# A change to a kernel

A Trainium2 kernel in raw Bass. Each change is traced through the code before it is run; then its result is given, and at the end why.

## The inputs

From the reference program:

~~~python
D_MODEL = 1024
BATCH = 1
SEQ = 1024
DEPTH = 1
CTX_LEN = 256
GRID_W = 64
CHUNK = 64
EPS = 1e-6
GLA_HEADS = 4
GLA_DK = 64
GLA_DV = 128
GLA_INNER = GLA_HEADS * GLA_DV
GLA_RANK = 16
GLA_GATE_NORM = 16.0
SSD_HEADS = 8
SSD_P = 64
SSD_N = 64
SSD_GROUPS = 2
SSD_INNER = SSD_HEADS * SSD_P
SSD_CONV_DIM = SSD_INNER + 2 * SSD_GROUPS * SSD_N
CONV_K = 3
D_MIX = GLA_INNER + SSD_INNER
D_FF = -(-8 * D_MODEL // (3 * 256)) * 256
PROJ_SIZES = (GLA_HEADS * GLA_DK, GLA_HEADS * GLA_DK, GLA_INNER, GLA_INNER, 2 * GLA_RANK,
              SSD_INNER, SSD_CONV_DIM, 2 * SSD_HEADS)
D_IN_PROJ = sum(PROJ_SIZES)
PROJ_SPLITS = tuple(int(s) for s in np.cumsum(PROJ_SIZES)[:-1])
DEPTH_2 = 2
N_META = 16
POOL_WIDTH = D_MODEL // 2
POOL_WINDOWS = (2, 4, 8, 16)
POOL_GROUPS = len(POOL_WINDOWS)
POOL_GROUP_DIM = POOL_WIDTH // POOL_GROUPS
N_HEADS = 8
QK_NOPE_DIM = 64
QK_ROPE_DIM = 32
QK_HEAD_DIM = QK_NOPE_DIM + QK_ROPE_DIM
V_HEAD_DIM = 64
MLA_WIDTH = N_HEADS * V_HEAD_DIM
def setup_inputs(seed=0):
    out = dict(first_inputs(seed))
    for name, value in second_inputs(seed + 1).items():
        if name != "x":
            out[name + "_2"] = value
    return out
def setup_inputs(seed=0):
    import zlib
    import numpy as np
    out = dict(_drawn_inputs(seed))
    spreads = {}
    factors = {'ctx': 2.94,
     'c_ctx': 4.583,
     'conv_b': 5.998,
     'gla_bg_f': 3.611,
     'gla_bg_b': 3.731,
     'meta_tokens_2': 6.7,
     'norm_gain_2': 8.0,
     'pool_scale_2': 8.0,
     'q_a_norm_gain_2': 8.0,
     'kv_a_norm_gain_2': 8.0,
     'w_q_b_2': 3.538,
     'q_norm_gain_2': 8.0,
     'k_norm_gain_2': 8.0}
    for name, (base, spread) in spreads.items():
        noise = np.random.default_rng([zlib.crc32(name.encode()), seed]).standard_normal(out[name].shape)
        drawn = base * np.exp(spread * noise) if base else spread * noise
        out[name] = __import__('jax').numpy.asarray(drawn.astype(out[name].dtype))
    for name, factor in factors.items():
        out[name] = (out[name] * factor).astype(out[name].dtype)
    return out
~~~

## The kernel

This version passes the check below. Parts that the changes do not touch are left out, as marked.

~~~python
import concourse.bass as bass
from concourse import mybir
from contextlib import ExitStack
ALU = mybir.AluOpType
ACT = mybir.ActivationFunctionType
AX = mybir.AxisListType
F32 = mybir.dt.float32
F32R = mybir.dt.float32r
BF16 = mybir.dt.bfloat16
I32 = mybir.dt.int32
NCTX, NLAT, NT = 256, 1024, 1280
NM = 16
# ... lines 13 to 49 left out
CONSTS = ("ident", "ones", "le", "ge", "gt", "lt", "negS", "negT")
# ... lines 51 to 61 left out
for _name, _w in (("dtb", 16), ("alog", 16), ("dskip", 8), ("ssdn", 512), ("qk_0", 192), ("qk_1", 192),
# ... lines 63 to 67 left out
class Count:
    complete = False
    def __init__(self, sem):
        self.sem, self.n, self.at, self.said = sem, 0, {}, set()
    def up(self, *step, by=1):
        self.n += by
        if step:
            self.mark(*step)
        return self.sem, by
    def mark(self, *step):
        assert step not in self.said, step
        self.said.add(step)
        self.at[step] = self.n
    def __getitem__(self, step):
        step = step if isinstance(step, tuple) else (step,)
        return self.sem, self.at[step] if Count.complete else self.at.get(step, 1)
# ... lines 84 to 90 left out
        self.engine, self.ins = engine, ins
    def then_inc(self, sem, by):
        if self.ins is not None:
            self.ins.then_inc(sem, by)
        self.engine.last = (sem, self.engine.raised.get(sem.num, 0) + by)
        self.engine.raised[sem.num] = self.engine.last[1]
class Engine:
    def __init__(self, e=None):
        self.e, self.seen, self.raised, self.last = e, {}, {}, None
    def wait_ge(self, sem, v):
        if v > self.seen.get(sem.num, 0):
            self.seen[sem.num] = v
            if self.e is not None:
                self.e.wait_ge(sem, v)
# ... lines 105 to 108 left out
    def matmul(self, out, w, x, start, stop):
        return Issued(self, self.e and self.e.matmul(out, w, x, start=start, stop=stop, skip_group_check=True))
    def transpose(self, out, a, ident):
        return Issued(self, self.e and self.e.transpose(out, a, ident))
    def activation(self, out, a, func, scale=1.0, bias=None):
        e = self.own()
        if bias is None:
            return Issued(self, e and e.activation(out, a, func, scale=scale))
        return Issued(self, e and e.activation(out, a, func, bias=bias, scale=scale))
# ... lines 118 to 123 left out
    def tensor_copy(self, out, a):
        e = self.own()
        return Issued(self, e and e.tensor_copy(out, a))
    def tensor_tensor(self, out, a, b, op):
        e = self.own()
        return Issued(self, e and e.tensor_tensor(out, a, b, op))
    def tensor_scalar(self, out, a, s1, s2, op0, op1=None):
# ... lines 131 to 133 left out
        return Issued(self, e and e.tensor_scalar(out, a, s1, s2, op0, op1))
    def scalar_tensor_tensor(self, out, a, s, b, op0, op1):
        e = self.own()
        return Issued(self, e and e.scalar_tensor_tensor(out, a, s, b, op0, op1))
# ... lines 138 to 153 left out
    def dma_start(self, out, in_):
        return IssuedDma(self.e and self.e.dma_start(out, in_))
class IssuedDma:
    def __init__(self, ins):
        self.ins = ins
    def then_inc(self, sem, by):
        if self.ins is not None:
            self.ins.then_inc(sem, by)
# ... lines 162 to 183 left out
        self.seq, self.half, self.by, self.last, self.count = [], [], {}, {}, 0
# ... lines 185 to 197 left out
        self.by[u] = (count, step)
# ... lines 199 to 231 left out
def act_weights(e, W, upto):
    while W.hi_u <= min(upto, len(W.seq) - 1):
        u = W.hi_u
        W.hi_u += 1
        if W.seq[u][2]:
            continue
# ... lines 238 to 242 left out
def dve_weights(e, W, upto):
    while W.lo_u <= min(upto, len(W.seq) - 1):
        u = W.lo_u
        W.lo_u += 1
        if W.seq[u][2]:
            if W.seq[u][0] == "wm" and W.seq[u][1] >= 16:
                W.rows(e, W.seq[u][1])
            continue
# ... lines 251 to 257 left out
def pe_gemm(e, W, bank, psum, key, name, units, rhs, nch, N, done, count, M=128):
# ... lines 259 to 284 left out
def stages(n, s):
    for i in range(n + s - 1):
        for k in range(s):
            if 0 <= i - k < n:
                yield k, i - k, i
# ... lines 290 to 297 left out
def mixer(K):
    nc, I, W, bank, psum, C, R, P = K.nc, K.I, K.W, K.bank, K.psum, K.C, K.R, K.P
    mod, aff, idb, eps = K.mod, K.aff, K.idb, K.eps
    EPSC, ONEC = eps[:, 0:1], eps[:, 1:2]
    RS, ZS, YS = K.RS, K.ZS, K.YS
    smod, sproj, sssd, sgla = K.smod, K.sproj, K.sssd, K.sgla
    SIZE = 40362
    with ExitStack() as fk:
        mx = fk.enter_context(nc.sbuf_tensor("mixer", [128, SIZE], F32))
    with ExitStack() as fk:
        fk.enter_context(nc.sbuf_tensor("below_halves", [128, 23312], F32))
        hh = fk.enter_context(nc.sbuf_tensor("hh", [128, 8, 512], F32R))
        hl = fk.enter_context(nc.sbuf_tensor("hl", [128, 8, 512], F32R))
    with ExitStack() as fk:
        fk.enter_context(nc.sbuf_tensor("below_junk", [128, 14608], F32))
        junk = fk.enter_context(nc.sbuf_tensor("junk", [128, 1024], BF16))
    hold = K.hold[:, :, :].rearrange("p a b -> p (a b)")
    stage = K.W.S[:, :, :].rearrange("p a b -> p (a b)")
    def cut(x, off, shape):
        n = 1
        for d_ in shape:
            n *= d_
        x = x[:, off:off + n]
        if len(shape) == 2:
            return x.rearrange("p (a b) -> p a b", b=shape[1])
        if len(shape) == 3:
            return x.rearrange("p (a b c) -> p a b c", b=shape[1], c=shape[2])
        if len(shape) == 4:
            return x.rearrange("p (a b c d) -> p a b c d", b=shape[1], c=shape[2], d=shape[3])
        return x
    def at(off, *shape):
        return cut(mx, off, shape)
    def rb(r, kt, N):
        return r[:, None, :].broadcast_to([128, kt, N])
    cst1, row1 = at(0, 6, 128), at(768, ROW1)
    C.update({n: cst1[:, i, :] for i, n in enumerate(CONSTS[2:])})
    R.update({n: row1[:, a:b] for n, (a, b) in ROWS.items() if b <= ROW1})
    kT, qT, vt = at(1320, 2, NT), at(3880, 2, NLAT), at(5928, 10, 512)
    cbuf2 = at(1320, 1024)
    cbuf = at(13584, 1024)
    xin, tmp, rsd, ev = at(15120, 8, 512), at(19216, 8, 512), at(31504, 512), at(32016, 2, 512)
    xpx, xpc, ld = at(33040, 4, 18 * 66), at(37792, 5, 258), mx[0:64, 39082:39082 + NT]
    xbc, dtk = at(11048, 2, 18 * 66), at(13424, 10, 16)
    xtk = at(13584, 10, 512)
    dA, dx, al, ecf = at(18704, 10, 16), at(18864, 160), at(19024, 16), at(19040, 10, 16)
# ... lines 343 to 355 stand in the diff
    cq, yg = at(19240, 2, NLAT), at(27872, 4, NLAT)
    consts, cload, cload2, xd = K.sig("consts"), K.sig("cload"), K.sig("cload2"), K.sig("x_in")
    evd = [K.sig(f"silu_out{i}") for i in range(2)]
    zd = [K.sig(f"z_in{i}") for i in range(3)]
    ogd = [K.sig(f"ossd_out{i}") for i in range(2)]
    gin, gin2 = K.sig("gate_weights"), K.sig("levels_in")
    rd = [K.sig(f"r_in{i}") for i in range(2)]
    ygd = K.sig("ogla_out")
    K.mix_out = ((ogd[0], 6), (ogd[1], 7), (ygd, "all"))
# ... lines 365 to 368 left out
    def sp_mod(e):
        c0 = ROWS["c"][0]
        e.dma_start(cbuf2[:, :], I["row"][:, c0 + 1024:c0 + 2048].broadcast_to([128, 1024])).then_inc(
            *cload.up("ctx", by=16))
        e.dma_start(cbuf[:, :], I["row"][:, c0:c0 + 1024].broadcast_to([128, 1024])).then_inc(*cload2.up("lat", by=16))
    def act_consts(e):
        cst = I["cst"].rearrange("p (a b) -> p a b", b=128)
        c0 = ROWS["c"][0]
        e.dma_start(K.cst[:, :, :], cst[:, 0:2, :]).then_inc(*consts.up(by=16))
        e.dma_start(K.par[:, :], I["par"]).then_inc(*consts.up(by=16))
        e.dma_start(cst1[:, :, :], cst[:, 2:len(CONSTS), :]).then_inc(*consts.up(by=16))
        e.dma_start(row1[:, :], I["row"][:, 0:ROW1].broadcast_to([128, ROW1])).then_inc(*consts.up(by=16))
        e.dma_start(K.row[:, :], I["row"][:, ROW1:c0].broadcast_to([128, c0 - ROW1])).then_inc(
            *consts.up("all", by=16))
    def pool_mod(e):
        G = smod.pool
        e.memset(eps[:, 0:1], 1e-6).then_inc(*G.up())
        e.memset(eps[:, 1:2], 1.0).then_inc(*G.up("eps"))
        e.memset(xbc[:, :, :], 0.0).then_inc(*G.up())
        e.memset(xpx[:, :, :], 0.0).then_inc(*G.up())
        e.memset(xpc[:, :, :], 0.0).then_inc(*G.up())
        e.memset(ld[32:64, :], 1.0).then_inc(*G.up("zero"))
    def act_mod(e):
        A = smod.act
# ... lines 393 to 407 left out
    def dve_mod(e, beside):
        D = smod.dve
# ... lines 410 to 413 left out
        e.tensor_copy(idb[:, 0, :], C["ident"]).then_inc(*D.up())
        e.tensor_copy(idb[:, 1, :], C["negS"]).then_inc(*D.up())
        e.tensor_copy(idb[:, 2, :], C["negT"]).then_inc(*D.up("idb"))
# ... lines 417 to 457 left out
    def pe_root(e, ch):
# ... lines 459 to 463 left out
        e.matmul(psum[:, b, 0:N], C["ones"], tmp[:, 0, 0:N], True, True).then_inc(*sproj.pe.up("root", ch))
    def pe_steps(e, kk):
        T, A, D = sssd.pe, sssd.act, sssd.dve
        if kk == 0:
# ... lines 468 to 471 left out
            for t in range(10):
                ins = e.transpose(psum[:, b, t * 16:t * 16 + 16], ld[32:48, t * 128:(t + 1) * 128],
                                  C["ident"][32:48, 32:48])
            ins.then_inc(*T.up("dt"))
        if kk == 2:
# ... lines 477 to 480 left out
            for d in range(2):
                a_ = dA[:, :, d * 8:d * 8 + 8]
                e.matmul(psum[:, b, d * 80:d * 80 + 80], C["le" if d == 0 else "ge"], a_, True, True)
                e.matmul(psum[:, b, 160 + d * 80:240 + d * 80], C["gt" if d == 0 else "lt"], a_, True, True)
                ins = e.matmul(psum[:, b, 320 + d * 80:400 + d * 80], C["ones"], a_, True, True)
            ins.then_inc(*T.up("cums"))
    def act_steps(e, kk):
        T, A, D = sssd.pe, sssd.act, sssd.dve
        w0 = dx.rearrange("p (a b) -> p a b", b=16)
        if kk == 0:
            e.wait_ge(*D["dt0"])
            e.activation(w0, dtk, ACT.Abs).then_inc(*A.up())
            e.activation(w0, w0, ACT.Exp, scale=-1.0).then_inc(*A.up())
            e.activation(al, R["alog"], ACT.Exp).then_inc(*A.up())
            e.activation(w0, w0, ACT.Ln, bias=ONEC).then_inc(*A.up("sp"))
        if kk == 2:
            e.wait_ge(*T["cums"])
            v = psum[:, bank.of["cums"], :].rearrange("p (a b) -> p a b", b=8)
            for d in range(2):
                s8 = slice(d * 8, d * 8 + 8)
                e.activation(ecf[:, :, s8], v[:, d * 10:d * 10 + 10, :], ACT.Exp).then_inc(*A.up())
                e.activation(wsf[:, :, s8], v[:, 20 + d * 10:30 + d * 10, :], ACT.Exp).then_inc(*A.up())
                e.activation(eto[:, :, s8], v[:, 40 + d * 10:50 + d * 10, :], ACT.Exp).then_inc(*A.up())
            A.mark("eto")
    def dve_steps(e, kk):
        T, A, D = sssd.pe, sssd.act, sssd.dve
        w0 = dx.rearrange("p (a b) -> p a b", b=16)
        if kk == 0:
# ... lines 509 to 511 left out
            e.tensor_tensor(dtk, psum[:, bank.of["dt"], 0:160].rearrange("p (a b) -> p a b", b=16),
                            R["dtb"][:, None, :].broadcast_to([128, 10, 16]), ALU.add).then_inc(*D.up("dt0"))
        if kk == 1:
            e.wait_ge(*A["sp"])
            e.scalar_tensor_tensor(dtk, dtk, 0.0, w0, ALU.max, ALU.add).then_inc(*D.up())
            e.scalar_tensor_tensor(dA, dtk, -1.0, al[:, None, :].broadcast_to([128, 10, 16]), ALU.mult,
                                   ALU.mult).then_inc(*D.up("dA"))
        if kk == 3:
            e.wait_ge(*A["eto"])
            e.tensor_tensor(wsf, wsf, dtk, ALU.mult).then_inc(*D.up())
# ... lines 522 to 526 left out
        T, D, A = sproj.pe, sproj.dve, sproj.act
# ... lines 528 to 574 left out
    def act_proj(e):
        T, D, A, G = sproj.pe, sproj.dve, sproj.act, sproj.pool
        def step(s):
# ... lines 578 to 600 left out
            elif what[:3] == "aff":
                k = int(what[3])
                a, b = (aff[:, 0, :], mod[:, 0:8]) if ch else (aff[:, 1, :], mod[:, 48:56])
                e.wait_ge(*D["mul", ch, k // 4])
# ... lines 605 to 666 left out
    def dve_proj(e):
        T, D, A = sproj.pe, sproj.dve, sproj.act
        def step(s):
# ... lines 670 to 710 left out
            elif what[:3] == "mul":
# ... lines 712 to 714 left out
                e.tensor_tensor(x[:, ks], xin[:, ks, 0:N], rb(rsd[:, 0:N], 4, N), ALU.mult).then_inc(
                    *D.up("mul", ch, h))
# ... lines 717 to 744 left out
    def pool_proj(e):
        T, D, A, G = sproj.pe, sproj.dve, sproj.act, sproj.pool
        ring = 0
        def load(ch):
            src, s0, N, base = chunks[ch]
            if ch:
                e.wait_ge(*D["mul", ch - 1, 1])
            e.dma_start(xin[:, :, 0:N], I[src].rearrange("(k p) t -> p k t", p=128)[:, :, s0:s0 + N]).then_inc(
                *xd.up(ch, by=16))
        load(0)
        for ch, (src, s0, N, base) in enumerate(chunks):
            if ch == 0:
# ... lines 757 to 762 stand in the diff
                    e.dma_start(RS[:, m, s0:s0 + 512], ev[:, ring % 2, :]).then_inc(*evd[ring % 2].up(ring, by=16))
                    ring += 1
                for t in range(4):
# ... lines 766 to 769 left out
        G.mark("end")
# ... lines 771 to 775 left out
    def B8(a):
        return a[:, None, :].broadcast_to([128, 8, 128])
    def HB(a, n_):
# ... lines 779 to 787 stand in the diff
        for t in range(*BATCH[b]):
            k, free = bank.take(("g", t), D, "gtk", t, among=HIGH)
            for f in free:
                e.wait_ge(*f)
            e.wait_ge(*gin["wga"])
            e.matmul(psum[:, k, :], ld[:, t * 128:(t + 1) * 128], wga, True, True).then_inc(*T.up("g", t))
    def pe_sums(e, b):
        T, A, D = sgla.pe, sgla.act, sgla.dve
        for t in range(*BATCH[b]):
            k, free = bank.take(("cum", t), A, "cum", t, among=HIGH)
            for f in free:
                e.wait_ge(*f)
# ... lines 800 to 806 stand in the diff
        e.wait_ge(*sproj.act["end"])
        def turn(t):
            b, free = bank.take(("xt", t), A, "xt", t, among=LOW)
            for f in free:
                e.wait_ge(*f)
            for m in range(4):
                ins = e.transpose(psum[:, b, m * 128:(m + 1) * 128], xsrc(m, t), C["ident"])
# ... lines 814 to 820 stand in the diff
            for t in range(t0, t1):
                ins = e.transpose(psum[:, b, (t - t0) * 128:(t - t0 + 1) * 128], xsrc(4, t), C["ident"])
            ins.then_inc(*T.up("bt", t0))
        turn(TURNS[2])
        turn(TURNS[3])
        for s, n, r in stages(18, 2):
            if s == 0:
                t = STATES[n][2]
                b, free = bank.take(("st", n), D, "st", n, among=LOW)
                for f in free:
                    e.wait_ge(*f)
                e.wait_ge(*D["xw", n])
                for g in range(2):
# ... lines 834 to 850 stand in the diff
                b2, free = bank.take(("in", j), D, "in", j, n=2, among=(2, 3))
                for f in free:
                    e.wait_ge(*f)
# ... lines 854 to 863 left out
                e.wait_ge(*D["E2", j])
                for h in range(8):
                    hs = slice(h * 64, h * 64 + 64)
                    ins = e.matmul(psum[:, b, hs], Eb[:, s3, h, :], xtk[:, t, hs], True, True)
                ins.then_inc(*T.up("y", j))
            j = r
            if j < 8:
# ... lines 871 to 874 left out
                for d in range(2):
                    e.wait_ge(*D["rf", j, d])
                    for g in range(2):
# ... lines 878 to 883 stand in the diff
                for g in range(2):
                    gs = slice(g * 64, g * 64 + 64)
                    ins = e.matmul(psum[:, b + g, 0:128], xbc[gs, 0, js], xbc[gs, 1, js], True, True)
# ... lines 887 to 893 stand in the diff
                e.wait_ge(*D["ys", j])
                for m in range(4):
                    ms = slice(m * 128, (m + 1) * 128)
                    ins = e.transpose(psum[:, b, ms], ys[:, j % 3, ms], C["ident"])
                ins.then_inc(*T.up("T", j))
        T.mark("end")
    def act_gates(e, b):
        T, A, D = sgla.pe, sgla.act, sgla.dve
        t0, t1 = BATCH[b]
        w = cum[:, :, t0 * 128:t1 * 128]
        for t in range(t0, t1):
            e.wait_ge(*T["g", t])
            e.activation(cum[:, :, t * 128:(t + 1) * 128],
                         psum[:, bank.of["g", t], :].rearrange("p (x i) -> p x i", i=128), ACT.Abs).then_inc(*A.up())
        e.activation(w, w, ACT.Exp, scale=-1.0).then_inc(*A.up())
        e.activation(w, w, ACT.Ln, bias=ONEC).then_inc(*A.up("ln", b))
        for t in range(t0, t1):
            e.wait_ge(*T["cum", t])
            e.activation(cum[:, :, t * 128:(t + 1) * 128],
                         psum[:, bank.of["cum", t], :].rearrange("p (x i) -> p x i", i=128), ACT.Copy,
                         scale=1.0 / 16).then_inc(*A.up("cum", t))
    def act_ssd(e):
        T, A, D, G = sssd.pe, sssd.act, sssd.dve, sssd.pool
        sproj.all_end(e)
# ... lines 918 to 929 stand in the diff
                t = j + 2
                if j:
                    e.wait_ge(*G["dtm", j - 1])
                for h in range(8):
                    e.activation(dt1[:, h, :], C["ge"], ACT.Copy, scale=dtk[:, t, 8 + h:9 + h]).then_inc(*A.up())
                A.mark("dt1", j)
# ... lines 936 to 939 left out
                e.activation(Eb[:, j % 3], psum[:, b:b + 2, :].rearrange("p a (b c) -> p (a b) c", c=128),
                             ACT.Exp).then_inc(*A.up("Eb", j))
            j = r - 2
            if 0 <= j < 8:
# ... lines 944 to 946 left out
                    gs = slice(g * 256, g * 256 + 256)
                    e.square_sum(yb[:, 0, gs], ys[:, s3, gs], sm[:, s3, g:g + 1]).then_inc(*A.up())
                A.mark("sq", j)
# ... lines 950 to 956 stand in the diff
                e.copy(og[:, j % 2], psum[:, bank.of["T", j], :]).then_inc(*A.up("og", j))
        A.mark("end")
    def dve_gates(e, b):
# ... lines 960 to 974 stand in the diff
        cur = {}
        for s, n, r in stages(18, 2):
            i, d, t = STATES[n]
            if s == 0:
# ... lines 979 to 981 left out
                e.tensor_tensor(xw[:, n % 3, :].rearrange("p (h x) -> p h x", x=64),
                                xtk[:, t, :].rearrange("p (h x) -> p h x", x=64),
                                wsf[:, t, d * 8:d * 8 + 8, None].broadcast_to([128, 8, 64]), ALU.mult).then_inc(
                    *D.up("xw", n))
                continue
# ... lines 987 to 990 left out
            else:
                e.wait_ge(*D["st", n - 2])
                e.tensor_tensor(dst.rearrange("p (h x) -> p h x", x=64), cur[d].rearrange("p (h x) -> p h x", x=64),
                                et2[:, t, d, :, None].broadcast_to([128, 4, 64]), ALU.mult).then_inc(*D.up())
# ... lines 995 to 1014 stand in the diff
                    if j:
# ... lines 1016 to 1021 stand in the diff
                e.wait_ge(*T["bc", j])
                e.wait_ge(*A["Eb", j])
                for g in range(2):
# ... lines 1025 to 1029 left out
                e.wait_ge(*G["dtm", j])
                e.tensor_tensor(Eb[:, s3], Eb[:, s3], dtm[:, j % 2], ALU.mult).then_inc(*D.up("E2", j))
# ... lines 1032 to 1048 left out
            if 0 <= j < 8:
# ... lines 1050 to 1052 left out
                for g in range(2):
                    gs = slice(g * 256, g * 256 + 256)
                    e.scalar_tensor_tensor(ys[:, s3, gs], ys[:, s3, gs], sm[:, s3, 2 + g:3 + g], R["ssdn"][:, gs],
# ... lines 1056 to 1059 left out
            if 0 <= j < 8:
# ... lines 1061 to 1065 left out
                e.wait_ge(*G["yb1", j])
                e.tensor_tensor(y0, y0, yb[:, 1, :], ALU.add).then_inc(*D.up("y3", j))
                e.wait_ge(*zd[s3][j])
                e.tensor_tensor(y0, y0, zt[:, s3, :], ALU.mult).then_inc(*D.up("z", j))
        D.mark("end")
    cur_g = {}
    def pool_ssd(e):
# ... lines 1073 to 1102 stand in the diff
        stored_rz(e)
        e.wait_ge(*sssd.pe["states"])
        e.wait_ge(*D["st", 17])
        for j in range(8):
            if j >= 3:
# ... lines 1108 to 1114 stand in the diff
            if k == 1:
                b, free = bank.take(("kT", i), A, "kdt", i, among=(5,))
                for f in free:
                    e.wait_ge(*f)
                e.wait_ge(*D["kd", i])
                for d in range(2):
                    for f in range(2):
                        ins = e.transpose(psum[:, b, (2 * d + f) * 128:(2 * d + f + 1) * 128], kd[:, i % 2, d, f, :],
                                          C["ident"])
# ... lines 1124 to 1138 left out
    def act_states(e, r):
        T, A, D = sgla.pe, sgla.act, sgla.dve
        for k, i in state_pairs(r):
            if k == 0:
                if i >= 2:
                    e.wait_ge(*T["kT", i - 2])
                for d in range(2):
                    t = ORD[d][i]
                    for f in range(2):
# ... lines 1148 to 1160 stand in the diff
        for k, i in state_pairs(r):
            if k == 0:
                e.wait_ge(*A["kd", i])
                for d in range(2):
                    t = ORD[d][i]
# ... lines 1166 to 1172 stand in the diff
                    for d in range(2):
                        e.tensor_copy(sg0[:, d], psum[:, b, d * 256:d * 256 + 256].rearrange(
                            "p (f x) -> p f x", x=128)).then_inc(*D.up())
                        cur[d] = sg0[:, d]
                else:
                    e.wait_ge(*D["st", i - 1])
                    for d in range(2):
                        dst = SG[:, d, :, (i - 1) if d == 0 else (8 - i), :]
                        t = ORD[d][i]
                        for f in range(2):
                            o = (2 * d + f) * 128
                            e.scalar_tensor_tensor(dst[:, f, :], cur[d][:, f, :], esc[:, d * 2 + f, t:t + 1],
# ... lines 1185 to 1191 left out
    def two_pipes():
        for s, n, r in stages(4, 3):
            yield s + 1, n
        for s, n, r in stages(28, 4):
# ... lines 1196 to 1201 left out
    def pe_gla(e):
        T, A, D, G = sgla.pe, sgla.act, sgla.dve, sgla.pool
        for c, last in ((sssd.pe, "end"), (sssd.act, "end")):
            e.wait_ge(*c[last])
        T.mark("states")
        for s, n in two_pipes():
            if s == 2:
# ... lines 1209 to 1212 left out
                if Bs:
                    qs, ks = qe[:, sl_, 0, :], qe[:, sl_, 1, :]
                    e.wait_ge(*G["qs", n])
# ... lines 1216 to 1236 left out
        for s, n, r in stages(8, 2):
            if s == 0:
# ... lines 1239 to 1242 left out
                e.matmul(psum[:, b, :], C["ones"], dd[:, n % 2, 0, :], True, True).then_inc(*T.up("hn", n))
        T.mark("end")
    def act_gla(e):
        T, A, D, G = sgla.pe, sgla.act, sgla.dve, sgla.pool
        for s, n in two_pipes():
            if s == 0:
                e.wait_ge(*D["dd", n])
                e.activation(dd[:, n % 2], dd[:, n % 2], ACT.Exp).then_inc(*A.up("dd", n))
        lat = slice(256, NT)
        e.wait_ge(*T["lv", 31])
        for d, dst in ((0, qf_), (1, cq[:, :, :])):
            e.activation(dst, cum[:, d * 2:d * 2 + 2, lat], ACT.Exp).then_inc(*A.up("q", d))
# ... lines 1255 to 1259 left out
        for s, n, r in stages(8, 2):
# ... lines 1261 to 1270 left out
    def dve_gla(e):
        T, A, D, G = sgla.pe, sgla.act, sgla.dve, sgla.pool
# ... lines 1273 to 1275 left out
        for s, n in two_pipes():
            sl_, lo, f, Bs, q4, ql, kl = level_in(n)
            if s == 0:
# ... lines 1279 to 1281 left out
                cfv, cbv = w(cum[:, f, 256 + lo:768 + lo]), w(cum[:, 2 + f, 256 + lo:768 + lo])
# ... lines 1283 to 1285 left out
                if n >= 6:
                    e.wait_ge(*G["qs", n - 2])
# ... lines 1288 to 1297 left out
            elif s == 3:
# ... lines 1299 to 1302 left out
                if Bs == 0:
                    e.tensor_tensor(dst, pv, C["eye2"][:, None, None, :].broadcast_to([128, 2, 4, 128]),
                                    ALU.mult).then_inc(*D.up("lv", n))
                else:
                    mk = C[f"m{Bs}"].bitcast(I32)[:, None, None, :].broadcast_to([128, 2, 4, 128])
# ... lines 1308 to 1311 left out
        for s, n, r in stages(8, 2):
# ... lines 1313 to 1325 left out
    def pool_gla(e):
        T, A, D, G = sgla.pe, sgla.act, sgla.dve, sgla.pool
        for s, n in two_pipes():
            sl_, lo, f, Bs, q4, ql, kl = level_in(n)
            if s == 1 and Bs:
# ... lines 1331 to 1333 left out
                e.tensor_tensor(qe[:, sl_, 0, :], dd[:, sl_, 0, :], ql, ALU.mult).then_inc(*G.up("qs", n))
        G.mark("end")
        e.wait_ge(*D["hn", 7])
        e.dma_start(YS[:, 0:4, :], yg[:, :, :]).then_inc(*ygd.up("all", by=16))
    def sp_gla(e):
        D = sgla.dve
        e.wait_ge(*sgla.pe["st", 8])
        sp_weights(e, W, W.last["tok", 2, 1, 3] + W.NS)
        e.wait_ge(*sgla.pe["lv", 31])
        e.wait_ge(*sgla.act["q", 1])
# ... lines 1344 to 1373 left out
    def __init__(self, key, st, x, N, A, dst, sq4, rs, ready, nch=1, have=False, kt=8, dim=1024, free=(),
                 late=(), by_two=None):
        self.by_two = by_two
        self.key, self.st, self.x, self.N, self.A, self.dst, self.sq4, self.rs = key, st, x, N, A, dst, sq4, rs
# ... lines 1378 to 1389 left out
    T, A, D = n.st.pe, n.st.act, n.st.dve
# ... lines 1391 to 1399 left out
    T, A, D = n.st.pe, n.st.act, n.st.dve
# ... lines 1401 to 1414 left out
    T, A, D = n.st.pe, n.st.act, n.st.dve
# ... lines 1416 to 1442 left out
    A = h.st.act
# ... lines 1444 to 1450 left out
    A, D = h.st.act, h.st.dve
# ... lines 1452 to 1469 left out
def blocks(K):
    nc, I, W, bank, psum, C, R, P = K.nc, K.I, K.W, K.bank, K.psum, K.C, K.R, K.P
    mod, aff, cosn, eps = K.mod, K.aff, K.cosn, K.eps
    EPSC = eps[:, 0:1]
    XR, YS, OUT = K.XR, K.YS, K.OUT
# ... lines 1475 to 1499 left out
    XT = I["xT"].rearrange("(k p) t -> p k t", p=128)
# ... lines 1501 to 1504 left out
        return n, n.steps() + [("add", (key, ch, dst, n), k) for k in range(8)] + [("store", (key, ch), 0)]
# ... lines 1506 to 1560 left out
    def step_of(q, e):
        def run(s):
            what, n, k = s
            if what in ("sq", "root", "rec", "sc"):
                if q == "pe" and what == "root":
                    pe_norm(e, n, bank, psum, C["ones"])
# ... lines 1567 to 1583 left out
                e.tensor_tensor(dst[:, k], xc[:, k], yc[ch][:, k], ALU.add).then_inc(*D.up("add", (key, ch), k))
# ... lines 1585 to 1608 left out
        T, A, D = sout.pe, sout.act, sout.dve
# ... lines 1610 to 1627 left out
    def pool_out(e, bs):
        e.dma_start(yin[0][:, 0:4, :], YS[:, 0:4, 0:512]).then_inc(*yd[0].up("in", by=16))
        e.dma_start(yin[0][:, 4:8, :], YS[:, 4:8, 0:512]).then_inc(*yd[1].up("in", by=16))
        e.dma_start(yin[1], YS[:, :, 512:1024]).then_inc(*yd[2].up("in", by=16))
        e.dma_start(xc, XT[:, :, 0:512]).then_inc(*xld.up("x", 0, by=16))
        e.dma_start(XR[:, :, 0:NM], I["metaT"].rearrange("(k p) t -> p k t", p=128)).then_inc(
# ... lines 1634 to 1636 left out
    def dve_angles(e):
        D = sout.dve
# ... lines 1639 to 1643 left out
        e.tensor_tensor(ang, pf[:, :, None].broadcast_to([128, NTB, 16]),
                        R["invf"][:, None, :].broadcast_to([128, NTB, 16]), ALU.mult).then_inc(*D.up())
# ... lines 1646 to 1656 left out
    def pool_positions(e):
        e.wait_ge(*sout.pe["root", ("pre", 1), 0])
        pi_ = ar[:, 8 * U + 3200:8 * U + 3200 + NTB].bitcast(I32)
        e.dma_start(pi_, I["posT"]).then_inc(*posd.up("in", by=16))
    PARTS = ((0, 8), (8, 8), (16, 6))
    def pe_ffn(e, bs, ch, mid):
        T, A, D = sffn.pe, sffn.act, sffn.dve
# ... lines 1664 to 1680 left out
        T, A, D = sffn.pe, sffn.act, sffn.dve
# ... lines 1682 to 1711 left out
        T, A, D = sffn.pe, sffn.act, sffn.dve
# ... lines 1713 to 1895 left out
    def pe_lay1(e, bs, l):
        T, A, D = slay[l].pe, slay[l].act, slay[l].dve
# ... lines 1898 to 1914 left out
        for t in range(NTB):
            n = 128 if t < 8 else 16
            ins = e.transpose(psum[0:n, b, t * 32:t * 32 + 32], m.krow[:, t * 128:t * 128 + n], C["ident"][0:32, 0:32])
        ins.then_inc(*T.up("krt"))
    def act_lay1(e, bs, l):
        T, A, D = slay[l].pe, slay[l].act, slay[l].dve
# ... lines 1921 to 1937 left out
        T, A, D = slay[l].pe, slay[l].act, slay[l].dve
# ... lines 1939 to 1951 left out
    def pool_step(e, l, g, d, k):
        S, m = slay[l], M[l]
        G = S.pool
# ... lines 1955 to 1963 left out
        e.tensor_copy(dst[:, 0:d], src[:, 0:d]).then_inc(*G.up())
        e.tensor_tensor(dst[:, d:L2], src[:, d:L2], src[:, 0:L2 - d], ALU.add).then_inc(*G.up("run", g, k))
    def pool_end(e, l, g, wnd):
        S, m = slay[l], M[l]
        D, G = S.dve, S.pool
        u, src, other = m.upl[:, g, :], m.pa[:, g % 2, :], m.pa[:, (g + 1) % 2, 0:wnd]
        e.wait_ge(*G["run", g, g])
        e.tensor_tensor(other, src[:, 0:wnd], R["rcnt"][:, 0:wnd], ALU.mult).then_inc(*D.up())
# ... lines 1972 to 1987 left out
    def pe_att(e, bs, l):
        S, m = slay[l], M[l]
        T, A, D, G = S.pe, S.act, S.dve, S.pool
        for s, t, r in stages(NTB, 2):
            n, tk = rows_of(t), slice(t * 128, t * 128 + rows_of(t))
            if s == 0:
# ... lines 1994 to 2014 left out
                if t == 0:
# ... lines 2016 to 2019 left out
                    e.transpose(psum[0:96, b, 0:128], m.grow, C["ident"]).then_inc(*T.up("gains"))
            else:
                X = m.qt[0:n, t % 2]
                e.wait_ge(*D["x", t])
                for c in range(4):
# ... lines 2025 to 2027 left out
                    for h in range(4):
                        ins = e.transpose(psum[0:96, b, h * 128:h * 128 + n], X[:, c * 4 + h, :], C["ident"][0:n, 0:n])
# ... lines 2030 to 2045 left out
        for s, it, r in stages(NI, 4):
# ... lines 2047 to 2060 left out
            elif s == 1:
                e.wait_ge(*A["p", it])
                for hb, blocks_ in enumerate(turns_of(i)):
# ... lines 2064 to 2066 left out
                    for c, j in enumerate(blocks_):
                        w = rows_of(j)
                        ins = e.transpose(psum[0:w, b, c * n:c * n + n], m.pm[0:n, it % 2, j * 128:j * 128 + w],
                                          C["ident"][0:n, 0:n])
# ... lines 2071 to 2083 left out
            elif it % PER == PER - 1:
                e.wait_ge(*D["o", it])
                for c in range(3):
# ... lines 2087 to 2089 left out
                    for t in range(c * 3, c * 3 + 3):
                        n = rows_of(t)
                        ins = e.transpose(psum[:, b, (t % 3) * 128:(t % 3) * 128 + n], m.o(pr % 2, t), C["ident"][0:n, 0:n])
# ... lines 2093 to 2095 left out
    def act_att(e, bs, l):
        S, m = slay[l], M[l]
        T, A, D, G = S.pe, S.act, S.dve, S.pool
# ... lines 2099 to 2101 left out
        for s, t, r in stages(NTB, 2):
# ... lines 2103 to 2144 left out
        for s, it, r in stages(NI, 4):
# ... lines 2146 to 2149 left out
            if s == 0:
# ... lines 2151 to 2154 left out
                e.activation(m.pm[0:n, it % 2, 0:J], psum[0:n, b:b + nb, :].rearrange("p a b -> p (a b)")[:, 0:J],
                             ACT.Exp, bias=m.nmx[0:n, it % 4:it % 4 + 1]).then_inc(*A.up("p", it))
# ... lines 2157 to 2175 left out
    def dve_att(e, bs, l):
        S, m = slay[l], M[l]
        T, A, D, G = S.pe, S.act, S.dve, S.pool
        gq, gk = R[f"qk_{l}"][:, 0:96], R[f"qk_{l}"][:, 96:192]
# ... lines 2180 to 2185 left out
        t1, t2 = (x.rearrange("p (t x) -> p t x", x=32) for x in (m.tmp[:, 0:288], m.tmp[:, 288:576]))
        g32 = (g_[:, None, 64:96].broadcast_to([128, NTB, 32]) for g_ in (gq, gk))
        gq32, gk32 = g32
        e.tensor_tensor(t1, krt, krt, ALU.mult).then_inc(*D.up())
        e.tensor_reduce(m.krs, t1, ALU.add).then_inc(*D.up())
        e.tensor_tensor(krt, krt, gk32, ALU.mult).then_inc(*D.up())
        e.tensor_tensor(halves(t1), halves(krt), both(c_), ALU.mult).then_inc(*D.up())
        e.tensor_tensor(halves(t2), halves(krt), both(s_), ALU.mult).then_inc(*D.up())
        e.tensor_tensor(krt[:, :, 0:16], t1[:, :, 0:16], t2[:, :, 16:32], ALU.subtract).then_inc(*D.up())
        e.tensor_tensor(krt[:, :, 16:32], t1[:, :, 16:32], t2[:, :, 0:16], ALU.add).then_inc(*D.up("kr"))
# ... lines 2196 to 2201 left out
        for t in range(NTB):
            n = rows_of(t)
            X, rq = m.qt[0:n, t % 2], m.rq[0:n, t % 2, :]
            for g in range(2):
                kv = psum[0:n, bank.of["kv", l, t, g], :].rearrange("p (h x) -> p h x", x=128)
                e.wait_ge(*A["kn", t, g])
                if t == 0:
                    e.wait_ge(*G["ones", l])
# ... lines 2210 to 2268 left out
    def pool_att(e, bs, l):
        S, m = slay[l], M[l]
        T, A, D, G = S.pe, S.act, S.dve, S.pool
# ... lines 2272 to 2277 left out
        e.dma_start(m.wkv_all, I[f"wkv_{l}"]).then_inc(*wkd.up(l, by=16))
        e.wait_ge(*T["in", l])
        for g in range(2):
            e.dma_start(m.wq[g], I[f"wq_{l}"][:, g * 2304:(g + 1) * 2304].rearrange("p (k n) -> p k n", k=6)).then_inc(
                *wqd[g].up(l, by=16))
        e.wait_ge(*T["krt"])
        e.memset(m.vv[:, :, :, 64:65], 1.0).then_inc(*G.up("ones", l))
# ... lines 2285 to 2299 left out
    def pe_lay2(e, bs, l, half):
        S, m = slay[l], M[l]
        T, A, D = S.pe, S.act, S.dve
        h = h_again[l][half]
        def cut(x, k, ci):
            return x[:, k, ci * HC:(ci + 1) * HC]
# ... lines 2306 to 2330 left out
        T, A, D = S.pe, S.act, S.dve
# ... lines 2332 to 2376 left out
        T, A, D = S.pe, S.act, S.dve
# ... lines 2378 to 2434 left out
        T, A, D = S.pe, S.act, S.dve
# ... lines 2436 to 2523 left out
def build(nc, I, OUT, stop=0):
    kind = "Internal"
    K = Common()
    K.nc, K.I, K.OUT = nc, I, OUT
    K.XR = nc.dram_tensor("xr_scratch", [128, 8, L2], F32, kind=kind).ap()
    K.RS = nc.dram_tensor("r_scratch", [128, 4, NLAT], F32, kind=kind).ap()
    K.ZS = nc.dram_tensor("z_scratch", [128, 8, 512], F32, kind=kind).ap()
    K.YS = nc.dram_tensor("y_scratch", [128, 8, NLAT], F32, kind=kind).ap()
    with ExitStack() as root:
# ... lines 2533 to 2537 left out
        def sb(name, shape, dt=F32):
            return root.enter_context(nc.sbuf_tensor(name, shape, dt))
        K.psum = root.enter_context(nc.psum_tensor("psum", [128, 8, 512], F32))
        K.bank = Banks()
        S = sb("stage", [128, Weights.NS, 1024])
# ... lines 2543 to 2548 left out
        K.C = {n: K.cst[:, i, :] for i, n in enumerate(CONSTS[0:2])}
# ... lines 2550 to 2552 left out
        K.R = {n: K.row[:, a - ROW1:b - ROW1] for n, (a, b) in ROWS.items() if a >= ROW1 and n not in ("c", "cctx")}
# ... lines 2554 to 2559 left out
        K.smod, K.sproj, K.sssd, K.sgla, K.sout, K.sffn = (
            Stage(K, n) for n in ("mod", "proj", "ssd", "gla", "out", "ffn"))
# ... lines 2562 to 2600 left out
    A = np.asarray
# ... lines 2602 to 2680 left out
    aps, ins = {}, {}
# ... lines 2682 to 2692 left out
    ins = setup(nc, host_arrays(**inputs))
    r = _run(nc, [ins], core_ids=[0])
    return _np.ascontiguousarray(r.results[0]["out_0"].T)[None]
~~~

## The check

Each version is built for the chip and then run in the instruction-level simulator with its race detector on. The run must end, and the outputs must be finite and agree with the reference within bounds. A version can fail by a data race, a semaphore race, a deadlock, NaN or inf, wrong values, a read of memory that it has not written, or a refusal by the build. The simulator fills memory that was never written with NaN and refuses most reads of bytes that still belong to an earlier tile. The race detector takes semaphore waits and drains, with what follows from them, as order. Queue order serves between TensorE's matmuls and transposes, except in the row-tile case below; on another engine it does not order a compute instruction's write after an earlier compute instruction's read, whatever the distance. It also counts as data races, when nothing orders them, two engines on one PSUM bank and 32-partition quadrant, reads included; two matmuls from different row tiles of one tiling mode into one bank and quadrant; and two Pool instructions in which different Q7 cores both read or both write the same 16 partitions, the cores being counted from each operand's start partition. A wait on an engine's compute instruction covers its earlier compute instructions. Most reads of SBUF or PSUM bytes last written under another tensor's name are refused, padding included.

## Change 1, to the kernel above

~~~diff
--- before.py
+++ after.py
@@ -343,13 +343,14 @@
     wsf, eto, et2 = at(19200, 10, 16), at(19360, 10, 16), at(19520, 10, 2, 4)
     SS, SG = at(19600, 2, 8, 256), at(23696, 2, 2, 8, 128)
     esc, tot = at(27792, 4, 10), at(27832, 4, 10)
-    btk, xw, gtk, wga = at(27872, 10, 128), at(29152, 3, 512), at(30688, 3, 512), mx[0:64, 32224:32736]
+    btk, xw, wga = at(27872, 10, 128), at(29152, 3, 512), mx[0:64, 31504:32016]
     rf, Eb, dtm = at(27872, 2, 8, 128), at(29920, 3, 8, 128), at(32992, 2, 8, 128)
     zt, ys, yb = at(35040, 3, 512), at(36576, 3, 512), at(38112, 2, 512)
     og, sm = at(39136, 2, 512), at(40160, 3, 4)
     cum, sg0, lvc = cut(hold, 0, (4, NT)), cut(hold, 5120, (2, 2, 128)), cut(hold, 5632, (len(LEVELS), 128))
     dt1, st0 = cut(hold, 6656, (8, 128)), cut(hold, 6656, (2, 256))
     kd, kdt = cut(stage, 0, (2, 2, 2, 128)), cut(stage, 1024, (2, 2, 2, 128))
+    gtk = [at(o, 512) for o in (30688, 32016, 32528)] + [cut(stage, o, (512,)) for o in (0, 512)]
     for i_, n_ in enumerate(LEVELS):
         C[n_] = lvc[:, i_, :]
     att, qe, dd = at(11048, 2, 2, 8, 128), at(15144, 2, 2, 512), at(17192, 2, 2, 512)
@@ -757,6 +758,9 @@
                 e.wait_ge(*smod.dve["wm", 15])
             if ch < 2:
                 load(ch + 1)
+            else:
+                e.wait_ge(*D["mul", 2, 1])
+                e.dma_start(wga, I["wga"]).then_inc(*gin.up("wga", by=16))
             if ch:
                 for m in range(4):
                     e.wait_ge(*A["ring", ring])
@@ -779,9 +783,9 @@
         return a[:, :, None].broadcast_to([128, 8, n_])
     def state_of(d, idx):
         return st0[:, d, :] if idx == 0 else SS[:, d, (idx - 1) if d == 0 else (8 - idx), :]
-    LOW, HIGH = (0, 1, 2, 3), (4, 5, 6, 7)
-    BATCH = ((0, 4), (4, 8), (8, 10))
-    SUMMED = {10: 0, 14: 1, 18: 2}
+    LOW, HIGH = (0, 1), (2, 3, 4, 5, 6, 7)
+    BATCH = ((0, 5), (5, 10))
+    B_TILES = ((0, 4), (4, 8), (8, 10))
     TURNS = (0, 1, 2, 9, 3, 8, 4, 7, 5, 6)
     def pe_gates(e, b):
         T, D = sgla.pe, sgla.dve
@@ -800,7 +804,7 @@
             e.wait_ge(*D["gtk", t])
             for x in range(4):
                 xs = slice(x * 128, (x + 1) * 128)
-                ins = e.matmul(psum[:, k, xs], gtk[:, t % 3, xs], C["le"] if x < 2 else C["ge"], True, True)
+                ins = e.matmul(psum[:, k, xs], gtk[t % 5][:, xs], C["le"] if x < 2 else C["ge"], True, True)
             ins.then_inc(*T.up("cum", t))
     def pe_ssd(e):
         T, A, D, G = sssd.pe, sssd.act, sssd.dve, sssd.pool
@@ -814,7 +818,7 @@
             ins.then_inc(*T.up("xt", t))
         turn(TURNS[0])
         turn(TURNS[1])
-        for t0, t1 in BATCH:
+        for t0, t1 in B_TILES:
             b, free = bank.take(("bt", t0), D, "bt", t0, among=HIGH)
             for f in free:
                 e.wait_ge(*f)
@@ -834,17 +838,16 @@
                     gs = slice(g * 64, g * 64 + 64)
                     ins = e.matmul(psum[gs, b, 0:256], btk[:, t, gs], xw[:, n % 3, g * 256:g * 256 + 256], True, True)
                 ins.then_inc(*T.up("st", n))
-                if n < 6:
-                    turn(TURNS[4 + n])
-                continue
-            if r == 6:
-                pe_gates(e, 0)
-            if r in SUMMED:
-                pe_sums(e, SUMMED[r])
-                if SUMMED[r] < 2:
-                    pe_gates(e, SUMMED[r] + 1)
+                if n < 3:
+                    turn(TURNS[4 + 2 * n])
+                    turn(TURNS[5 + 2 * n])
+                if n == 3:
+                    pe_gates(e, 0)
+                if n == 12:
+                    pe_sums(e, 0)
+                    pe_gates(e, 1)
         T.mark("states")
-        for r in range(12):
+        for r in range(13):
             j = r - 2
             if 0 <= j < 8:
                 t, s3, js = j + 2, j % 3, slice(j * 128, (j + 1) * 128)
@@ -878,6 +881,8 @@
                         ins = e.matmul(psum[:, b + g, :], C["gt" if d == 0 else "lt"], rf[:, d, g * 4:g * 4 + 4, :],
                                        d == 0, d == 1)
                     ins.then_inc(*T.up("D", j, d))
+                if j == 0:
+                    pe_sums(e, 1)
                 b, free = bank.take(("bc", j), D, "E1", j, n=2, among=(2, 3))
                 for f in free:
                     e.wait_ge(*f)
@@ -887,7 +892,7 @@
                 ins.then_inc(*T.up("bc", j))
             pe_states(e, r - 1)
             j = r - 4
-            if j >= 0:
+            if 0 <= j < 8:
                 b, free = bank.take(("T", j), A, "og", j, among=(4,))
                 for f in free:
                     e.wait_ge(*f)
@@ -918,12 +923,13 @@
         for t in TURNS:
             e.wait_ge(*T["xt", t])
             e.copy(xtk[:, t, :], psum[:, bank.of["xt", t], :]).then_inc(*A.up("xt", t))
-        for b in range(3):
+        for b in range(2):
             act_gates(e, b)
         e.wait_ge(*D["st", 17])
-        e.wait_ge(*sgla.dve["tot"])
-        e.activation(esc, tot, ACT.Exp).then_inc(*sgla.act.up("esc"))
-        for r in range(12):
+        for r in range(13):
+            if r == 1:
+                e.wait_ge(*sgla.dve["tot"])
+                e.activation(esc, tot, ACT.Exp).then_inc(*sgla.act.up("esc"))
             act_states(e, r - 1)
             j = r
             if j < 8:
@@ -950,7 +956,7 @@
                 e.activation(sm[:, s3, 2:4], sm[:, s3, 0:2], ACT.Sqrt, scale=1.0 / 256, bias=EPSC).then_inc(
                     *A.up("rt", j))
             j = r - 4
-            if j >= 0:
+            if 0 <= j < 8:
                 e.wait_ge(*T["T", j])
                 if j >= 2:
                     e.wait_ge(*ogd[j % 2][j - 2])
@@ -960,15 +966,15 @@
         T, A, D = sgla.pe, sgla.act, sgla.dve
         e.wait_ge(*A["ln", b])
         for t in range(*BATCH[b]):
-            if t >= 3:
-                e.wait_ge(*T["cum", t - 3])
-            e.scalar_tensor_tensor(gtk[:, t % 3, :].rearrange("p (x i) -> p x i", i=128),
+            if t >= 5:
+                e.wait_ge(*T["cum", t - 5])
+            e.scalar_tensor_tensor(gtk[t % 5].rearrange("p (x i) -> p x i", i=128),
                                    psum[:, bank.of["g", t], :].rearrange("p (x i) -> p x i", i=128), 0.0,
                                    cum[:, :, t * 128:(t + 1) * 128], ALU.min, ALU.subtract).then_inc(*D.up("gtk", t))
     def dve_ssd(e):
         T, A, D, G = sssd.pe, sssd.act, sssd.dve, sssd.pool
         sproj.all_end(e)
-        for t0, t1 in BATCH:
+        for t0, t1 in B_TILES:
             e.wait_ge(*T["bt", t0])
             e.tensor_copy(btk[:, t0:t1, :], psum[:, bank.of["bt", t0], 0:(t1 - t0) * 128].rearrange(
                 "p (t x) -> p t x", x=128)).then_inc(*D.up("bt", t0))
@@ -995,20 +1001,22 @@
                 e.wait_ge(*T["st", n])
                 e.tensor_tensor(dst, dst, ps, ALU.add).then_inc(*D.up("st", n))
             cur[d] = dst
-            if r == 10:
+            if n == 9:
                 stored_rz(e)
-            if r in SUMMED:
-                dve_gates(e, SUMMED[r])
-        for c, s in ((sgla.act, ("cum", 9)), (sgla.pe, ("cum", 9)), (T, "states")):
-            e.wait_ge(*c[s])
-        for x in range(4):
-            c = cum[:, x, :].rearrange("p (t i) -> p t i", i=128)
-            e.tensor_copy(tot[:, x, :], c[:, :, 127 if x < 2 else 0]).then_inc(*sgla.dve.up())
-        sgla.dve.mark("tot")
+                dve_gates(e, 0)
+        e.wait_ge(*T["states"])
+        def totals():
+            e.wait_ge(*sgla.act["cum", 9])
+            for x in range(4):
+                c = cum[:, x, :].rearrange("p (t i) -> p t i", i=128)
+                e.tensor_copy(tot[:, x, :], c[:, :, 127 if x < 2 else 0]).then_inc(*sgla.dve.up())
+            sgla.dve.mark("tot")
         def v4(a):
             return a.rearrange("p (g h x) -> p g h x", g=2, x=64)
-        for r in range(12):
+        for r in range(13):
             j = r
+            if r == 1:
+                totals()
             if j < 8:
                 t = j + 2
                 for d in range(2):
@@ -1016,6 +1024,8 @@
                         e.wait_ge(*T["D", j - 1, d])
                     e.tensor_tensor(rf[:, d], B8(C["le" if d == 0 else "ge"]), HB(dA[:, t, d * 8:d * 8 + 8], 128),
                                     ALU.mult).then_inc(*D.up("rf", j, d))
+            if r == 0:
+                dve_gates(e, 1)
             j = r - 1
             if 0 <= j < 8:
                 b, s3 = bank.of["bc", j], j % 3
@@ -1073,30 +1083,31 @@
         T, A, D, G = sssd.pe, sssd.act, sssd.dve, sssd.pool
         sproj.all_end(e)
         stored_rz(e)
-        e.dma_start(wga, I["wga"]).then_inc(*gin.up("wga", by=16))
         e.dma_start(lvc, I["cst"].rearrange("p (a b) -> p a b", b=128)[:, len(CONSTS):, :]).then_inc(
             *gin2.up("lvc", by=16))
         e.wait_ge(*T["states"])
         e.wait_ge(*D["st", 17])
         e.wait_ge(*sgla.pe["cum", 9])
-        for s, j, r in stages(8, 5):
-            t, s2 = j + 2, j % 2
-            if s == 0:
-                if j >= 2:
-                    e.wait_ge(*D["E2", j - 2])
-                e.tensor_tensor(dtm[:, s2], B8(C["le"]), HB(dtk[:, t, 0:8], 128), ALU.mult).then_inc(*G.up())
-                e.wait_ge(*A["dt1", j])
-                e.tensor_tensor(dtm[:, s2], dtm[:, s2], dt1[:, :, :], ALU.add).then_inc(*G.up("dtm", j))
-            elif s == 2:
+        for r in range(12):
+            j = r - 2
+            if 0 <= j < 8:
                 if j:
                     e.wait_ge(*D["y3", j - 1])
                 e.tensor_tensor(yb[:, 1, :].rearrange("p (h x) -> p h x", x=64),
-                                xtk[:, t, :].rearrange("p (h x) -> p h x", x=64), HB(R["dskip"], 64),
+                                xtk[:, j + 2, :].rearrange("p (h x) -> p h x", x=64), HB(R["dskip"], 64),
                                 ALU.mult).then_inc(*G.up("yb1", j))
-            elif s == 4:
+            j = r
+            if j < 8:
+                if j >= 2:
+                    e.wait_ge(*D["E2", j - 2])
+                e.tensor_tensor(dtm[:, j % 2], B8(C["le"]), HB(dtk[:, j + 2, 0:8], 128), ALU.mult).then_inc(*G.up())
+                e.wait_ge(*A["dt1", j])
+                e.tensor_tensor(dtm[:, j % 2], dtm[:, j % 2], dt1[:, :, :], ALU.add).then_inc(*G.up("dtm", j))
+            j = r - 4
+            if 0 <= j < 8:
                 e.wait_ge(*A["og", j])
-                e.dma_start(YS[:, 4:8, j * 128:(j + 1) * 128], og[:, s2].rearrange("p (m x) -> p m x", x=128)).then_inc(
-                    *ogd[s2].up(j, by=16))
+                e.dma_start(YS[:, 4:8, j * 128:(j + 1) * 128], og[:, j % 2].rearrange(
+                    "p (m x) -> p m x", x=128)).then_inc(*ogd[j % 2].up(j, by=16))
         G.mark("end")
     def sp_ssd(e):
         D = sssd.dve
@@ -1108,7 +1119,7 @@
                 e.wait_ge(*D["z", j - 3])
             e.dma_start(zt[:, j % 3, :], ZS[:, j, :]).then_inc(*zd[j % 3].up(j, by=16))
     def state_pairs(i):
-        return [(k, i - k) for k in range(3) if 0 <= i - k < 9]
+        return [(k, i - k) for k in range(4) if 0 <= i - k < 9]
     def pe_states(e, r):
         T, A, D = sgla.pe, sgla.act, sgla.dve
         for k, i in state_pairs(r):
@@ -1148,13 +1159,13 @@
                         e.activation(kd[:, i % 2, d, f, :], cum[:, d * 2 + f, t * 128:(t + 1) * 128], ACT.Exp, scale=-1.0,
                                      bias=tot[:, d * 2 + f, t:t + 1]).then_inc(*A.up())
                 A.mark("kd", i)
-            elif k == 1:
+            elif k == 2:
                 e.wait_ge(*T["kT", i])
                 if i >= 2:
                     e.wait_ge(*T["st", i - 2])
                 e.copy(kdt[:, i % 2].rearrange("p d f x -> p (d f) x"),
                        psum[:, bank.of["kT", i], :].rearrange("p (a x) -> p a x", x=128)).then_inc(*A.up("kdt", i))
-        if r == 10:
+        if r == 11:
             A.mark("states")
     def dve_states(e, r, cur):
         T, A, D = sgla.pe, sgla.act, sgla.dve
@@ -1166,7 +1177,7 @@
                     e.tensor_tensor(kd[:, i % 2, d], kd[:, i % 2, d], kT[:, :, t * 128:(t + 1) * 128],
                                     ALU.mult).then_inc(*D.up())
                 D.mark("kd", i)
-            elif k == 2:
+            elif k == 3:
                 e.wait_ge(*T["st", i])
                 b = bank.of["gs", i]
                 if i == 0:
~~~

### Trace

1. The hunks in order.
 - Layout: `wga` moves to mx 31504:32016. `gtk` becomes five slots: mx 30688, 32016, 32528 and stage 0, 512.
 - `pool_proj`: the `wga` DMA now starts in chunk 2, after `D["mul", 2, 1]`.
 - `LOW` becomes banks 0,1 and `HIGH` banks 2 to 7. There are two gate batches, and `B_TILES` keeps the old `btk` split.
 - `pe_sums` indexes `gtk[t % 5]`.
 - `pe_ssd`: two turns per state for n<3, gates 0 at n=3, sums 0 and gates 1 at n=12, sums 1 at r=0. The loop is 13 long, with a guard on T.
 - `act_ssd`: two batches, `esc` moved to r=1, guard on og.
 - `dve_gates` uses five slots. `dve_ssd` runs gates 0 after n=9 and gates 1 at r=0, with totals at r=1.
 - `pool_ssd`: reordered loop, `wga` DMA removed.
 - `state_pairs` has four steps. ACT's `kdt` is at k=2, DVE's `st` at k=3, and the mark at 11.

2. Layout in words. `btk` is 27872:29152, `xw` 29152:30688, `gtk[0]` 30688:31200, `wga` 31504:32016, `gtk[1]` 32016:32528, `gtk[2]` 32528:33040. No two overlap. `hl` is another tensor: 23312+4096+4096 = 31504, exactly where `wga` begins, so no `hl` write lands in `wga`. `gtk[3]` and `gtk[4]` are stage 0:1024, the bytes of `kd`. `kdt` is 1024:2048.

3. Does the early `wga` DMA hit `rsd` (31504, 512 words)? The chunks are 256, 512 and 512 tokens. The last printed reads of `rsd` are the chunk 2 muls, and Pool waits on `mul 2,1`, whose wait covers the earlier DVE work. Pool by then has stored every chunk 1 ring entry, so ACT is not left waiting for an `ev` slot. PE reads `wga` only after `gin["wga"]`; one DMA increments it by 16, so the wait needs the full count.

4. `gtk[1]` and `gtk[2]` lie on `ev`. The call `stored_rz(e)` precedes `dve_gates(e, 0)` at n=9, and `sproj.all_end(e)` comes earlier still. The body of `stored_rz` is left out; the old `gtk` also overlapped `ev` and relied on it. The stage slots are written after `all_end`. The printed SP code shows no refill until `sp_gla`, after `st 8`.

5. Can `kd` overwrite `gtk[3]` or `gtk[4]` while PE reads them for t=8,9? ACT writes `kd` for i=0 in r=1, after `sgla.dve["tot"]`. `totals()` waits on `sgla.act["cum", 9]`, and that followed `T["cum", 9]`. The chain orders PE's last read before the write.

6. Later overlays. `rf` is 27872:29920, on `btk` and `xw` only. DVE waits `T["states"]`, so dropping the cum 9 waits there is harmless. `Eb` slot 0 is 29920:30944, overlapping `gtk[0]`. ACT's `Eb 0` reads the D accumulation and bc comes after it on PE. Its own wait line is left out (936 to 939), but ACT has already finished `act_gates(1)`, hence waited on cum 9, which covers every `gtk` and `wga` read. `dtm` slot 0 starts at 32992, inside `gtk[2]`; Pool waits `sgla.pe["cum", 9]`.

7. Two LOW banks: does PE stall for ever? Turns 0,1 fill both and turns 2,3 wait for ACT copies. At n=0: st 0 takes one, turn 4 the other, and turn 5 may wait on DVE st 0. DVE reaches st 0 after `xw 1`. `STATES` is left out; the order 0,1,2,9,3,8 of `TURNS` suggests early states need tiles 0 and 1. At n=1, turn 7 may wait on st 1, behind `xw 2`; at n=2, turn 9 on st 2, behind `xw 3`, which needs st 0. Any tile among the first four turns is ready, so no cycle appears. All ten turns are issued after n=2.

8. Gate batch 0: g 0..4 use five of six HIGH banks and `btk` owners are released by DVE's first copies. ACT takes g after its xt copies, then `ln 0`. DVE writes `gtk` 0..4 after st 9; nothing PE needs to reach that point depends on it. At n=12 PE sums t=0..4, and ACT evacuates `cum`. Then g 5 takes the bank of g 4, released by its `gtk` write on DVE, and g 6..9 take banks released by those evacuations. DVE still finishes st 10..17, which need only st matmuls.

9. Gate batch 1: DVE writes `rf` for j=0, then waits `ln 1`; for t=5 it waits `T["cum", 0]`, already issued. PE runs D for j=0, then sums t=5..9. ACT evacuates `cum`, waits st 17 and only then reaches Eb. Suspicion: if a cum took the bank pair of D 0, PE would wait on Eb 0, and ACT would be held before it by cum. The D `among` is left out (871 to 874). bc and in use 2,3, T uses 4, kT uses 5; D is in 0,1 or 6,7. With 0,1, outside the new HIGH, no cycle exists. The narrowed LOW fits that, but no printed line proves it.

10. Totals at r=1: DVE waits cum 9, ACT waits tot, and `Eb 0` was issued before. ACT's `kd` reads `tot` after that wait, and DVE's later use of `esc` follows its wait on `A["kd", i]`.

11. States pipeline: for i=0, kd has index 0, kT 1, kdt 2, DVE st 3. For i=8 the last is 11, reached by r=12. `kT i` in bank 5 waits on `kdt i-1`, which ACT does at index i+1, at the start of its iteration, while PE is past bc. `kdt` waits T st i-2, PE index i. No cycle. PE's gs branch is in lines 1124 to 1138; it would sit at k=2, its old place, and waits on kdt at the same index, which ACT can issue. Any DVE end mark in `dve_states` is in omitted lines.

12. Pool order: at r, `yb1 r-2` waits `y3 r-3`, then `dtm r` waits `E2 r-2`. Middle trip r=4: yb1 2 needs y3 1, DVE's r=3 if y3 lags by two; dtm 4 then needs E2 2 (DVE r=3) and dt1 4, and dt1 4 needs dtm 3. No later product is demanded. The last store, j=7, is at r=11. At r=12 PE and ACT skip j=8 by their new guards.

13. PSUM ownership changes pass through `bank.take` and its waits. The Trainium skill's PSUM page requires ordering by bank and quadrant, including reads; ACT's Abs read of g is covered through `ln` and `gtk`.

14. The riskiest new access is `gtk[3]`/`gtk[4]` under `kd`, closed by the `tot` wait. The leftover risk is a hang through the unseen D banks. The forecast is a pass.

Verdict before the run: it passes the check (chance of passing: 77 in 100).

### Result

The version passed the check. It also gave the right result on a Trainium2 chip.

## Why change 1 passed

A near version deadlocked:

~~~text
DeadlockException: Deadlock detected!
simulate(): machine quiescent with 13 timeline(s) still parked — deadlock:
  Core 0: DVE waits for PE, PE waits for DVE.
  Core 0: DVE is stuck at I-28030 (EventSemaphore, just before kernel.py:137): gla_pe (Sem118) is 5 and must be >= 6. PE I-1732 (Matmult, kernel.py:110) would add 1, but comes 8 instructions after I-1722, where PE is stuck; 80 more instructions would add to it.
  Core 0: PE is stuck at I-1722 (Matmult, kernel.py:110): ssd_dve (Sem116) is 40 and must be >= 41. DVE I-28037 (TensorTensor, kernel.py:129) would add 1, but comes 5 instructions after I-28030, where DVE is stuck; 134 more instructions would add to it.
[cut]
~~~

From that version to this one:

~~~diff
--- before.py
+++ after.py
@@ -345,5 +345,4 @@
     esc, tot = at(27792, 4, 10), at(27832, 4, 10)
     btk, xw, wga = at(27872, 10, 128), at(29152, 3, 512), mx[0:64, 31504:32016]
-    gtk = [at(o, 512) for o in (30688, 32016, 32528)]
     rf, Eb, dtm = at(27872, 2, 8, 128), at(29920, 3, 8, 128), at(32992, 2, 8, 128)
     zt, ys, yb = at(35040, 3, 512), at(36576, 3, 512), at(38112, 2, 512)
@@ -352,4 +351,5 @@
     dt1, st0 = cut(hold, 6656, (8, 128)), cut(hold, 6656, (2, 256))
     kd, kdt = cut(stage, 0, (2, 2, 2, 128)), cut(stage, 1024, (2, 2, 2, 128))
+    gtk = [at(o, 512) for o in (30688, 32016, 32528)] + [cut(stage, o, (512,)) for o in (0, 512)]
     for i_, n_ in enumerate(LEVELS):
         C[n_] = lvc[:, i_, :]
@@ -805,5 +805,5 @@
             for x in range(4):
                 xs = slice(x * 128, (x + 1) * 128)
-                ins = e.matmul(psum[:, k, xs], gtk[t % 3][:, xs], C["le"] if x < 2 else C["ge"], True, True)
+                ins = e.matmul(psum[:, k, xs], gtk[t % 5][:, xs], C["le"] if x < 2 else C["ge"], True, True)
             ins.then_inc(*T.up("cum", t))
     def pe_ssd(e):
@@ -967,7 +967,7 @@
         e.wait_ge(*A["ln", b])
         for t in range(*BATCH[b]):
-            if t >= 3:
-                e.wait_ge(*T["cum", t - 3])
-            e.scalar_tensor_tensor(gtk[t % 3].rearrange("p (x i) -> p x i", i=128),
+            if t >= 5:
+                e.wait_ge(*T["cum", t - 5])
+            e.scalar_tensor_tensor(gtk[t % 5].rearrange("p (x i) -> p x i", i=128),
                                    psum[:, bank.of["g", t], :].rearrange("p (x i) -> p x i", i=128), 0.0,
                                    cum[:, :, t * 128:(t + 1) * 128], ALU.min, ALU.subtract).then_inc(*D.up("gtk", t))
~~~

The change enlarges the first gate batch to tiles 0 to 4, while PE sums it only at `if n == 12:`. On DVE, `dve_gates(e, 0)` follows state 9, when only `xw` 0 to 10 have been issued. All five `gtk` writes must therefore finish without any cumulative sum. Five slots and `if t >= 5:` secure this: batch 0 takes no reuse wait. In batch 1 tiles 5 to 9 wait for sums 0 to 4, which PE issues at n=12, before `T.mark("states")`, which DVE has already awaited.

The near version kept three slots with `e.wait_ge(*T["cum", t - 3])`. At t=3 DVE waits for `cum` 0. `gla_pe` stands at 5, the five `g` increments, and `cum` 0 would be the sixth, as the message says. PE is held before it on `ssd_dve`, 40 against 41. That is likely `D["xw", 11]`, which follows the blocked `gtk` writes on DVE. The deciding rule comes from the code: a slot's reuse wait must not need a PE instruction that lies behind DVE's own later product. The message confirms the cycle. The new slots 3 and 4 share bytes with `kd`; the `tot` wait before `kd` orders those accesses.

The trace in hindsight. The forecast was right. Step 8 decided the batch 0 order, but it never tested the reuse wait `if t >= 5:` there; step 9 tested it only for batch 1. Step 8 is false in "which need only st matmuls": states 13 to 17 have their matmuls behind `pe_sums(e, 0)` and `pe_gates(e, 1)` on PE, so they also need the `gtk` writes of tiles 0 to 4 and ACT's release of banks. Step 5 correctly closed the `kd` overlay. Steps 4, 7, 9 and 11 leaned on left-out lines: `stored_rz`, `STATES`, D's banks, and PE's state branch. The result settles their doubts about a hang or a race in this version, without showing which banks D uses.

To carry over. When a batch grows and its consumer moves later, compare the slot count with the batch size, and check that each reuse wait names an instruction the other engine can issue without anything this engine produces afterwards.
